# A change to a kernel

A Trainium2 kernel in Tile for eight cores. Each change is traced through the code before it is run; then its result is given, and at the end why.

## The inputs

From the reference program:

~~~python
D_MODEL = 2048
BATCH = 1
SEQ = 1024
DEPTH = 2
HEAD_DIM = 128
WIDTH_A = D_MODEL // 2
WIDTH_B = D_MODEL // 2
N_HEADS_A = WIDTH_A // HEAD_DIM
N_HEADS_B = WIDTH_B // HEAD_DIM
CHUNK = 128
Q_BLOCK = 128
SSM_WIDTH = D_MODEL // 2
SSM_GROUP = 16
SSM_GROUPS = SSM_WIDTH // SSM_GROUP
SSM_STATE = 64
EPS = 1e-6
DT_MIN = 1e-3
DT_MAX = 1e-1
kernel_name = "hybrid_sgu_stickbreak_s5_adaln"
_drawn_inputs = setup_float32
def setup_float32(seed: int = 0) -> dict:
    key = jax.random.key(0)
    ks = jax.random.split(key, 24)
    n_even = (DEPTH + 1) // 2
    n_odd = DEPTH // 2
    d = D_MODEL
    nrm = jax.random.normal
    w_in_ab_cols = 3 * WIDTH_A + 4 * WIDTH_B
    log_dt = jax.random.uniform(ks[20], (n_odd, SSM_GROUPS), minval=math.log(DT_MIN), maxval=math.log(DT_MAX))
    n_idx = jnp.arange(SSM_STATE, dtype=jnp.float32)
    return {
        "x": nrm(ks[0], (BATCH, SEQ, d)),
        "c": nrm(ks[1], (BATCH, d)),
        "ln_pre_g": 1.0 + 0.02 * nrm(ks[2], (DEPTH, d)),
        "ln_post_g": 1.0 + 0.02 * nrm(ks[3], (DEPTH, d)),
        "w_mod": nrm(ks[4], (DEPTH, d, 3 * d)) * d ** -0.5,
        "b_mod": 0.02 * nrm(ks[5], (DEPTH, 3 * d)),
        "w_in_ab": nrm(ks[6], (n_even, d, w_in_ab_cols)) * d ** -0.5,
        "w_out_ab": nrm(ks[7], (n_even, WIDTH_A + WIDTH_B, d)) * (WIDTH_A + WIDTH_B) ** -0.5,
        "sgu_norm_g": 1.0 + 0.02 * nrm(ks[8], (n_even, WIDTH_A)),
        "sgu_w": nrm(ks[9], (n_even, N_HEADS_A, CHUNK, CHUNK)) * CHUNK ** -0.5,
        "sgu_b": 1.0 + 0.02 * nrm(ks[10], (n_even, N_HEADS_A, CHUNK)),
        "w_in_ssm": nrm(ks[11], (n_odd, d, 2 * SSM_WIDTH)) * d ** -0.5,
        "w_out_ssm": nrm(ks[12], (n_odd, SSM_WIDTH, d)) * SSM_WIDTH ** -0.5,
        "lam_re": -0.5 + 0.01 * nrm(ks[13], (n_odd, SSM_GROUPS, SSM_STATE)),
        "lam_im": math.pi * n_idx + 0.01 * nrm(ks[14], (n_odd, SSM_GROUPS, SSM_STATE)),
        "b_re": nrm(ks[15], (n_odd, SSM_GROUPS, SSM_STATE, SSM_GROUP)) * (2 * SSM_GROUP) ** -0.5,
        "b_im": nrm(ks[16], (n_odd, SSM_GROUPS, SSM_STATE, SSM_GROUP)) * (2 * SSM_GROUP) ** -0.5,
        "c_re": nrm(ks[17], (n_odd, SSM_GROUPS, SSM_GROUP, SSM_STATE)) * (2 * SSM_STATE) ** -0.5,
        "c_im": nrm(ks[18], (n_odd, SSM_GROUPS, SSM_GROUP, SSM_STATE)) * (2 * SSM_STATE) ** -0.5,
        "d_skip": nrm(ks[19], (n_odd, SSM_WIDTH)),
        "log_dt": log_dt,
        "w_glu": nrm(ks[21], (n_odd, SSM_WIDTH, SSM_WIDTH)) * SSM_WIDTH ** -0.5,
        "b_glu": 0.02 * nrm(ks[22], (n_odd, SSM_WIDTH)),
    }
def setup_float32(seed=0):
    import zlib
    import numpy as np
    out = dict(_drawn_inputs(seed))
    spreads = {}
    factors = {'ln_pre_g': 2.723,
     'ln_post_g': 3.915,
     'sgu_norm_g': 144.712,
     'sgu_b': 86.394,
     'lam_re': 200.0,
     'b_glu': 8.0,
     'lam_im': 16.772,
     'b_re': 30.496,
     'b_im': 27.74,
     'c_re': 28.632,
     'c_im': 30.802,
     'log_dt': 21.604}
    for name, (base, spread) in spreads.items():
        noise = np.random.default_rng([zlib.crc32(name.encode()), seed]).standard_normal(out[name].shape)
        drawn = base * np.exp(spread * noise) if base else spread * noise
        out[name] = __import__('jax').numpy.asarray(drawn.astype(out[name].dtype))
    for name, factor in factors.items():
        out[name] = (out[name] * factor).astype(out[name].dtype)
    return out
def setup_inputs():
    return {k: jnp.asarray(v).astype(jnp.bfloat16) for k, v in setup_float32(0).items()}
~~~

## The kernel

This version passes the check below. Parts that the changes do not touch are left out, as marked.

~~~python
import math
import numpy as np
import ml_dtypes
import concourse.bass as bass
from concourse.libnrt import PhysicalAddress, get_dma_mask_from_physical, logical_to_physical_core_id
from concourse import mybir
BF = mybir.dt.bfloat16
F32 = mybir.dt.float32
A = mybir.AluOpType
AF = mybir.ActivationFunctionType
ds = bass.ds
GROUP = [list(range(8))]
EPS = 1e-6
TAP = None
OFF = {"gg1": 38.5, "yg": 30, "jr": 18, "yg2": 22, "junk": 26, "xn": 30, "xnT": 34, "fr": 0, "fk": 2.25, "sn": 4.5, "cs": 6.75, "mg": 9, "pwr": 9.25, "pwi": 9.5, "br_": 10.25, "bi_": 10.5, "tb": 10.75, "bb0": 11, "bb1": 11.5, "CT0": 12, "CT1": 12.5, "cm0": 13, "cm1": 14, "cm2": 15, "cm3": 16, "cn": 17, "bre": 17.5, "bim": 17.75, "WBn": 39.75, "qT": 0, "kT": 2, "vt": 4, "ga": 6, "gu": 6, "vh": 8, "sbz": 10, "mixa": 12, "mixb": 14, "sza": 16, "sg": 18, "keep": 19, "beta": 27, "Sx": 31, "w": 35.5, "wT": 37.5, "ra": 0, "rb": 2, "tt": 19, "dg": 21, "jk": 19, "jq": 16, "on_t": 22, "fs": 18, "xn1": 0, "h1": 4, "usend": 8, "urecv": 10, "sz": 12, "zsg": 14, "X": 16, "m4": 18, "n4": 18, "Xp": 22, "Gs": 26, "Hs": 28, "gsend": 30.5, "grecv": 32.5, "y2": 34.5, "gsz": 36.5, "sgl": 14, "jk2": 18}
W8 = ("core_a", "core_b", "hbm")
def input_shard_spec():
    s8 = (None, W8)
    return {
        "x": (None, W8, None),
        "sgu_norm_g": s8,
        "sgu_w": (None, W8, None, None),
# ... lines 23 to 32 left out
def _consts():
    i = np.arange(128)
    ident = np.eye(128)
    neg = np.where(i[None, :] >= i[:, None], -1e30, 0.0)
    tril = np.where(i[None, :] <= i[:, None], 1.0, 0.0)
    ints = np.broadcast_to(i[None, :], (128, 128))
    bd = np.where((i[:, None] // 64) == (np.arange(32)[None, :] // 16), 1.0, 0.0)
    return np.concatenate([ident, neg, tril, ints, bd], 1).astype(ml_dtypes.bfloat16)
def tap(nc, name, ap):
    if TAP is not None and name in TAP:
        d = nc.dram_tensor("tap_" + name, list(ap.shape), ap.dtype)
        nc.sync.dma_start(out=d[tuple(slice(None) for _ in ap.shape)], in_=ap)
def kernel(tc, ins, outs):
    nc = tc.nc
    PE, ACT, DVE, POOL, SP = nc.tensor, nc.scalar, nc.vector, nc.gpsimd, nc.sync
    out = outs[0]
    mm = PE.matmul
    cinl = nc.inline_tensor(_consts())
    KB = 1024
# ... lines 52 to 57 left out
    ):
        if True:
            def pst(shape=(128, 512), dt=F32):
                return ps.tile(list(shape), dt, name="ps", tag="ps")
            def bt(shape, off, name):
                return big.tile(shape, BF, name=name, offset=off)
            def ct(shape, dt, name):
                return cst.tile(shape, dt, name=name)
            def t1(shape, dt, name, bufs=1, o=None):
                return ph.tile(shape, dt, name=name, bufs=bufs, offset=int((OFF[name] if o is None else o) * KB))
            def fl(t):
                return t[:].rearrange("p a b -> p (a b)")
            def c2(t):
                return t.rearrange("p (R i) -> p R i", i=2)
# ... lines 72 to 77 left out
            rowA = ct([50, 128], BF, "rowA")
            rowL = ct([32, 128], BF, "rowL")
            rowB = ct([96, 128], BF, "rowB")
            ldt = ct([4, 2], BF, "ldt")
            ws = ct([128, 128], BF, "ws")
            wsT = ct([128, 128], BF, "wsT")
            brow = ct([128, 128], BF, "brow")
            bre = t1([128, 4, 16], BF, "bre")
            bim = t1([128, 4, 16], BF, "bim")
            cn = t1([128, 2, 2, 64], BF, "cn")
            def tiles_of(name):
                return ins[name][:, :].rearrange("l (k p) -> (l k) p", p=128)
            ACT.dma_start(out=rowC[:], in_=ins["c"][0].rearrange("(k p) -> k p", p=128))
            ACT.dma_start(out=cc_[:], in_=cinl[:, :])
# ... lines 92 to 94 left out
            small1 = [
                (rowA[0:32], tiles_of("ln_post_g")),
                (rowA[32:40], tiles_of("b_glu")),
                (rowA[40:41], ins["d_skip"][:, :]),
                (rowA[41:42], ins["sgu_norm_g"][:, :]),
                (rowA[42:46], ins["lam_re"][0].rearrange("(p g) n -> p (g n)", g=2)),
                (rowA[46:50], ins["lam_im"][0].rearrange("(p g) n -> p (g n)", g=2)),
            ]
            small2 = [
                (ldt[:], ins["log_dt"][0].rearrange("(p g) -> p g", g=2)),
                (ws[:], ins["sgu_w"][0, 0]),
                (cn[:, 0, 0, :], ins["c_re"][0].rearrange("g c n -> (g c) n")),
                (cn[:, 1, 0, :], ins["c_im"][0].rearrange("g c n -> (g c) n")),
            ]
            small3 = [
                (bre[:], ins["b_re"][0].rearrange("(p g) n c -> (g n) p c", g=2)),
                (bim[:], ins["b_im"][0].rearrange("(p g) n c -> (g n) p c", g=2)),
                (brow[:], ins["sgu_b"][0, 0].partition_broadcast(128)),
            ]
            ident, neg, tril = cc_[:, 0:128], cc_[:, 128:256], cc_[:, 256:384]
            ints, bdm = cc_[:, 384:512], cc_[:, 512:544]
            wm0 = bt([128, 16, 4, 128], 0, "wm0")
            wmsrc = [ins["w_mod"][l].rearrange("(k p) (s c) -> p k s c", p=128, s=3) for l in range(2)]
            for k4 in range(4):
                for sg in range(2):
                    SP.dma_start(
                        out=wm0[:, 4 * k4 : 4 * k4 + 4, 2 * sg : 2 * sg + 2, :].rearrange("p k i c -> p k (i c)"),
                        in_=wmsrc[0][:, 4 * k4 : 4 * k4 + 4, sg, ds(spid * 256, 256)],
                    )
            win = [bt([128, 4, 7, 128], 96 * KB + 7 * KB * q, f"win{q}") for q in range(4)]
            wsrc = ins["w_in_ab"][0].rearrange("(k p) (s c) -> p k s c", p=128, s=7)
            def load_win(q, segs):
                for s in segs:
                    SP.dma_start(out=win[q][:, :, s, :], in_=wsrc[:, 4 * q : 4 * q + 4, s, ds(spid * 128, 128)])
            def gate(ap):
                POOL.memset(ap, 0.0)
            nhalf = ct([128, 16], F32, "nhalf")
# ... lines 132 to 135 left out
            DVE.memset(ones[:], 1.0)
            def rstd_of(ss, n, name):
                w = ss.shape[1]
                ms = ct([128, w], F32, name + "_ms")
                r = ct([128, w], F32, name)
                DVE.tensor_scalar(ms[:], ss, 1.0 / n, EPS, A.mult, A.add)
                POOL.tensor_tensor(r[:], ms[:], nhalf[:, 0:w], A.pow)
                return r
            NP = [(0, 2), (2, 2), (4, 4), (8, 4), (12, 4)]
            hTt = [bt([128, 8, n, 128], 64 * KB + 2 * KB * k, f"hT{i}") for i, (k, n) in enumerate(NP)]
            def hv(kt):
                for i, (k, n) in enumerate(NP):
                    if k <= kt < k + n:
                        return hTt[i][:, :, kt - k, :]
# ... lines 150 to 165 left out
            for o_, i_ in small1 + small2:
                ACT.dma_start(out=o_, in_=i_)
            modg = ct([128, 8, 4], F32, "modg")
            pm = pst()
            def mod0(k0, k1):
                for kt in range(k0, k1):
                    for i in range(4):
                        mm(
                            pm[:, i : i + 1], wm0[:, kt, i, :], cond[:, kt : kt + 1],
                            start=(kt == 0 and i == 0), stop=(kt == 15), skip_group_check=True,
                        )
            mod0(0, 4)
            with tc.collective(replica_groups=GROUP, shared_outs=[h[:] for h in hTt] + [modg[:]], sems=6) as cc:
# ... lines 179 to 204 left out
                mod0(4, 16)
                mods = ct([128, 4], F32, "mods")
                DVE.tensor_copy(mods[:], pm[:, 0:4])
                KT = ct([128, 8, 128], BF, "KT")
# ... lines 209 to 211 left out
                def piece(q):
                    k, n = NP[q]
                    incs[q] = cc.remote_dma_broadcast_einops(
                        hTt[q][:].rearrange("p R k t -> p R (k t)"),
                        xnT[:, k : k + n, :].rearrange("p k t -> p (k t)"),
                        remote_sem=cc.sems[q], repeat="R p f -> S p R f",
                    )
                def wait(q):
                    cc.wait_inc(cc.sems[q], incs[q], acquire=[hTt[q][:]])
                def arrived(q):
                    POOL.tensor_copy(dum[0:1, q : q + 1], hTt[q][0:1, 0, 0, 0:1])
# ... lines 223 to 228 left out
                wait(0)
                cc.wait_inc(cc.sems[5], im, acquire=[modg[:]])
                arrived(0)
                piece(1)
# ... lines 233 to 246 left out
                wait(4)
                POOL.memset(KT[:], 0.0)
            for s in (6, 0, 2):
                for q in range(4):
# ... lines 251 to 258 left out
            WO = list(zip([8, 9, 10, 11, 12, 13, 14, 15, 0, 1, 2, 3, 4, 5, 6, 7],
                          [48, 52, 56, 60, 0, 4, 8, 12, 16, 20, 24, 28, 32, 36, 40, 44]))
            wout = {}
            for k, o in WO:
                wout[k] = bt([128, 2048], o * KB, f"wout{k}")
                SP.dma_start(out=wout[k][:], in_=ins["w_out_ab"][0, k * 128 : k * 128 + 128, :])
            tpa = pst((128, 1024), BF)
            PE.transpose(tpa[:, 0:50], rowA[0:50, :], ident[0:50, 0:50])
            DVE.tensor_copy(colA[:, 48:98], tpa[:, 0:50])
            DVE.tensor_tensor(ws[:], ws[:], tril, A.mult)
            tpw = pst((128, 1024), BF)
            PE.transpose(tpw[:, 0:128], ws[:], ident)
            DVE.tensor_copy(wsT[:], tpw[:, 0:128])
            dtc = ct([128, 4], F32, "dtc")
            ldx = ct([4, 2, 64], BF, "ldx")
            DVE.tensor_copy(ldx[:], ldt[:].unsqueeze(2).to_broadcast([4, 2, 64]))
            tpd = pst((128, 1024), BF)
            PE.transpose(tpd[:, 0:4], ldx[:].rearrange("p g n -> p (g n)"), ident[0:4, 0:4])
            DVE.tensor_copy(dtc[:], tpd[:, 0:4])
            ACT.activation(dtc[:], dtc[:], AF.Exp)
            for o_, i_ in small3:
                ACT.dma_start(out=o_, in_=i_)
            DVE.tensor_copy(cn[:, :, 1, :], cn[:, :, 0, :])
            CT = [ct([128, 4, 32], F32, f"CT{i}") for i in range(2)]
            for i in range(2):
                tpc = pst((128, 1024), BF)
                PE.transpose(tpc[:, 0:128], cn[:, i].rearrange("p a n -> p (a n)"), ident)
                DVE.tensor_tensor(
                    CT[i][:], tpc[:, 0:128].rearrange("p (q c) -> p q c", q=4),
                    bdm.unsqueeze(1).to_broadcast([128, 4, 32]), A.mult,
                )
# ... lines 290 to 294 left out
            def apply(k0, k1):
                for kt in range(k0, k1):
                    v = hv(kt)
                    DVE.tensor_scalar(v, v, G0[:, kt : kt + 1], sh0[:, kt : kt + 1], A.mult, A.add)
            CA = ct([128, 9, 2, 4, 32], BF, "CA")
# ... lines 300 to 322 left out
            def tables():
                lr, li = colA[:, 90:94], colA[:, 94:98]
                def s4(name, w=4):
                    return ct([128, w], F32, "s4" + name)
                lrdt, th, kk, rt, ft = s4("a"), s4("b"), s4("c"), s4("d"), s4("e")
                MAGIC = 12582912.0
                TWO_PI = 2.0 * math.pi
# ... lines 330 to 366 left out
                SC = TWO_PI * (1.0 - 3e-7)
# ... lines 368 to 395 left out
                def b16(t):
                    return t[:].unsqueeze(2).to_broadcast([128, 4, 16])
# ... lines 398 to 469 left out
            S_ = 1.0 / math.sqrt(128.0)
# ... lines 471 to 475 left out
            def silu_to(dst, p, nm):
                sg = t1([128, 512], BF, nm, 1 if nm == "sg" else 2)
                ACT.activation(sg[:], p[:], AF.Sigmoid)
                DVE.tensor_tensor(dst, p[:], sg[:], A.mult)
            def proj2(seg, hf, fin):
                p = pst()
                for kt in range(16):
                    mm(
                        p[:], win[kt // 4][:, kt % 4, seg, :], hv(kt)[:, 4 * hf : 4 * hf + 4, :],
                        start=(kt == 0), stop=(kt == 15),
                    )
                    if kt == 15:
                        fin(p)
                    if kt % 4 == 3:
                        yield
            def gelus(ps_):
                for hf in range(2):
                    ACT.activation(gu[:, 512 * hf : 512 * hf + 512], ps_[hf][:], AF.Gelu_apprx_tanh)
            def p2all():
                for hf in (1, 0):
                    yield from proj2(6, hf, lambda p, hf=hf: silu_to(sbz[:, 512 * hf : 512 * hf + 512], p, "sg"))
                au = []
                yield from proj2(0, 0, au.append)
                yield from proj2(0, 1, lambda p: gelus(au + [p]))
                for hf in range(2):
                    yield from proj2(2, hf, lambda p, hf=hf: silu_to(sza[:, 512 * hf : 512 * hf + 512], p, "sg"))
            p2 = p2all()
            def fill(n):
                for _ in range(n):
                    next(p2, None)
            st = {}
            def attn_z(i):
                L = (i + 1) * 128
                keep = t1([128, 1024], F32, "keep", 2)
                beta = t1([128, 1024], BF, "beta", 2)
                Sx = t1([128, 1026], BF, "Sx", 2)
                w = t1([128, 1024], BF, "w")
                st[i] = w
                for c0 in range(0, L, 512):
                    n = min(512, L - c0)
                    z = pst()
                    last = c0 + n == L
                    if last:
                        mm(z[:, n - 128 : n], ident, neg, start=True, stop=False, skip_group_check=True)
                    mm(z[:, 0:n], qT[:, i * 128 : i * 128 + 128], kT[:, c0 : c0 + n], start=not last, stop=True,
                       skip_group_check=True)
                    ACT.activation(keep[:, c0 : c0 + n], z[:, 0:n], AF.Sigmoid, scale=-S_)
                    ACT.activation(beta[:, c0 : c0 + n], z[:, 0:n], AF.Sigmoid, scale=S_)
                DVE.memset(Sx[:, L + 1 : L + 2], 1.0)
                DVE.tensor_tensor_scan(
                    Sx[:, 1 : L + 1][:, ::-1], keep[:, 0:L][:, ::-1], zero[:].to_broadcast([128, L]), 1.0, A.mult, A.add
                )
                DVE.tensor_tensor(w[:, 0:L], beta[:, 0:L], Sx[:, 2 : L + 2], A.mult)
            def attn_t(i):
                L = (i + 1) * 128
                w = st[i]
                wT = t1([128, 1024], BF, "wT")
                st[i] = wT
                tp = pst((128, 1024), BF)
                for kb in range(i + 1):
                    PE.transpose(tp[:, kb * 128 : kb * 128 + 128], w[:, kb * 128 : kb * 128 + 128], ident)
                ACT.copy(wT[:, 0:L], tp[:, 0:L])
            def attn_o(i):
                wT = st[i]
                o = pst()
                for kb in range(i + 1):
                    mm(o[:, 0:128], vt[:, kb, :], wT[:, kb * 128 : kb * 128 + 128], start=(kb == 0), stop=(kb == i))
                DVE.tensor_tensor(mixb[:, i, :], o[:, 0:128], sbz[:, i * 128 : i * 128 + 128], A.mult)
# ... lines 544 to 546 left out
            def sgu_a():
                for n in range(8):
                    jk = t1([128, 128], BF, "jk", 2)
                    DVE.scalar_tensor_tensor(
                        jk[:], ga[:, n, :], 1.0, ga[:, n, :], A.mult, A.mult, accum_out=ssv[:, n : n + 1]
                    )
                rsv = rstd_of(ssv[:], 128, "rsv")
                tts["r"] = rsv
            def sgu_b():
                rsv = tts["r"]
                for n in range(8):
                    DVE.tensor_scalar(vh[:, n, :], ga[:, n, :], rsv[:, n : n + 1], None, A.mult)
            def sgu_s(hf):
                s_ = pst()
                for j in range(4):
                    mm(s_[:, j * 128 : j * 128 + 128], vh[:, 4 * hf + j, :], wsT[:], start=(j == 0), stop=True,
                       skip_group_check=True)
                mv = mixa[:, 4 * hf : 4 * hf + 4, :]
                DVE.scalar_tensor_tensor(
                    mv, s_[:].rearrange("p (n t) -> p n t", n=4), colA[:, 89:90],
                    brow[:].unsqueeze(1).to_broadcast([128, 4, 128]), A.mult, A.add,
                )
            def mixa_mul(hf, t):
                mv = mixa[:, 4 * hf : 4 * hf + 4, :].rearrange("p n t -> p (n t)")
                DVE.tensor_tensor(mv, mv, t[:, 512 * hf : 512 * hf + 512], A.mult)
            modr = ct([128, 8], F32, "modr")
            modrg = ct([128, 8, 8], F32, "modrg")
            def mod_rest():
                pr = pst()
                for kt in range(16):
                    for i in range(8):
                        mm(
                            pr[:, i : i + 1], wmr[:, kt, i, :], cond[:, kt : kt + 1],
                            start=(kt == 0 and i == 0), stop=(kt == 15), skip_group_check=True,
                        )
                    if kt % 4 == 3:
                        yield
                DVE.tensor_copy(modr[:], pr[:, 0:8])
                with tc.collective(replica_groups=GROUP, shared_outs=[modrg[:]], sems=1) as cc:
                    ir = cc.remote_dma_broadcast_einops(
                        modrg[:], modr[:], remote_sem=cc.sems[0], repeat="R p f -> S p R f"
                    )
                    cc.wait_inc(cc.sems[0], ir, acquire=[modrg[:]])
            sgu_a()
            attn_z(7)
            attn_z(6)
            fill(6)
            sgu_b()
            mr = mod_rest()
            order = [7, 6, 5, 4, 3, 2, 1, 0]
            for n_, i in enumerate(order):
                attn_t(i)
                fill(1)
                attn_o(i)
                if n_ + 2 < 8:
                    attn_z(order[n_ + 2])
                if i in (6, 5, 4, 3):
                    next(mr)
                if i == 4:
                    sgu_s(0)
                    sgu_s(1)
                fill(1)
                if i == 3:
                    next(mr, None)
                if i == 1:
                    mixa_mul(0, gu)
                    mixa_mul(1, gu)
            for _ in p2:
                pass
            mixa_mul(0, sza)
            mixa_mul(1, sza)
            tap(nc, "mixb", mixb[:])
            tap(nc, "mixa", mixa[:])
            ra = t1([128, 8, 128], BF, "ra")
            rb = t1([128, 8, 128], BF, "rb")
            with tc.collective(replica_groups=GROUP, shared_outs=[rb[:], ra[:]], sems=2) as cc:
                ib = cc.remote_dma_broadcast_einops(rb[:], mixb[:], remote_sem=cc.sems[0], rearrange="R p S f -> S p R f")
                ia = cc.remote_dma_broadcast_einops(ra[:], mixa[:], remote_sem=cc.sems[1], rearrange="R p S f -> S p R f")
                cc.wait_inc(cc.sems[0], ib, acquire=[rb[:]])
                cc.wait_inc(cc.sems[1], ia, acquire=[ra[:]])
            wu = [bt([128, 1024], 64 * KB + 2 * KB * k, f"wu{k}") for k in range(16)]
            wz = [bt([128, 1024], 96 * KB + 2 * KB * k, f"wz{k}") for k in range(16)]
            gate(wu[0][0:1, 0:1])
            for k in range(16):
                SP.dma_start(out=wu[k][:], in_=ins["w_in_ssm"][0, k * 128 : k * 128 + 128, 0:1024])
            for k in range(16):
                SP.dma_start(out=wz[k][:], in_=ins["w_in_ssm"][0, k * 128 : k * 128 + 128, 1024:2048])
            gg = [ct([128, 2048], BF, "gg0"), t1([128, 2048], BF, "gg1")]
            sh1 = ct([128, 16], F32, "sh1")
# ... lines 636 to 638 left out
            DVE.tensor_tensor(G1[:], G1[:], colA[:, 32:48], A.mult)
            def gates(l, i0, b0):
                gc = ct([128, 16], F32, f"gc{l}")
                DVE.tensor_tensor(c2(gc[:]), modrg[:, :, i0 : i0 + 2], c2(colB[:, b0 : b0 + 16]), A.add)
                DVE.tensor_tensor(gc[:], gc[:], colA[:, 48 + 16 * l : 64 + 16 * l], A.mult)
                gch = ct([128, 16], BF, f"gch{l}")
                DVE.tensor_copy(gch[:], gc[:])
                for b4 in range(4):
                    pg = pst()
                    for j in range(4):
                        kt = 4 * b4 + j
                        mm(
                            pg[:, j * 128 : j * 128 + 128], gch[:, kt : kt + 1].to_broadcast([128, 128]), ident,
                            start=(j == 0), stop=True, skip_group_check=True,
                        )
                    ACT.copy(gg[l][:, 512 * b4 : 512 * b4 + 512], pg[:])
            yps = [pst() for _ in range(4)]
            WK = [k for k, o in WO]
            def lt0(k):
                return (ra if k < 8 else rb)[:, k % 8, :]
# ... lines 659 to 672 left out
            for b in range(4):
                c = slice(512 * b, 512 * b + 512)
                for n_, k in enumerate(WK[10:]):
                    mm(yps[b][:], lt0(k), wout[k][:, c], start=False, stop=(n_ == 5))
                jq = t1([128, 512], BF, "jq", 2)
                ACT.activation(jq[:], yps[b][:], AF.Square, accum_out=ssy[:, b : b + 1])
                DVE.tensor_tensor(yg[:, c], yps[b][:], gg[0][:, c], A.mult)
                jq = t1([128, 512], BF, "jq", 2)
                ACT.activation(jq[:], yg[:, c], AF.Square, accum_out=syy[:, b : b + 1])
                if b == 3:
                    sst = ct([128, 1], F32, "sst")
                    DVE.tensor_reduce(sst[:], ssy[:], mybir.AxisListType.X, A.add)
                    rsy0 = rstd_of(sst[:], 2048, "rsy0")
                jr = t1([128, 512], BF, "jr", 2)
                DVE.scalar_tensor_tensor(jr[:], yg[:, c], 2.0, x_sb[:, c], A.mult, A.mult, accum_out=sxy[:, b : b + 1])
# ... lines 688 to 696 left out
            h1 = t1([128, 16, 128], BF, "h1")
            pu = [pst() for _ in range(2)]
            gates(1, 6, 80)
            WB = ct([128, 8, 2, 128], BF, "WB")
            for h in range(2):
                tpx = pst((128, 1024), BF)
                for j in range(8):
                    PE.transpose(tpx[:, j * 128 : j * 128 + 128], WBn[:, 4 * h + j // 2, j % 2, :], ident)
                (DVE.tensor_copy if h else ACT.copy)(WB[:, 4 * h : 4 * h + 4].rearrange("p s i n -> p (s i n)"), tpx[:])
            def x1_chunk(b):
                c = slice(512 * b, 512 * b + 512)
                DVE.scalar_tensor_tensor(x1[:, c], yg[:, c], rsy0[:, 0:1], x_sb[:, c], A.mult, A.add)
                DVE.tensor_scalar(xn1[:, c], x1[:, c], rs1[:, 0:1], None, A.mult)
            tpy = {}
            def h1_t(b):
                tpy[b] = pst((128, 1024), BF)
                for j in range(4):
                    kt = 4 * b + j
                    PE.transpose(tpy[b][:, j * 128 : j * 128 + 128], xn1[:, kt * 128 : kt * 128 + 128], ident)
# ... lines 716 to 728 left out
            def u_chunk(b):
                for kt in range(4 * b, 4 * b + 4):
                    for m in range(8):
                        mm(
                            pu[m // 4][:, (m % 4) * 128 : (m % 4) * 128 + 128], wu[kt][:, m * 128 : m * 128 + 128],
                            h1[:, kt, :], start=(kt == 0 and m % 4 == 0), stop=(kt == 15), skip_group_check=True,
                        )
# ... lines 736 to 761 left out
            with tc.collective(replica_groups=GROUP, shared_outs=[urecv[:]], sems=1) as cc:
# ... lines 763 to 765 left out
                )
                cc.wait_inc(cc.sems[0], iu, acquire=[urecv[:]])
            wglu = bt([128, 8, 1024], 48 * KB, "wglu")
            wos = [bt([128, 2048], 4 * KB * k, f"wos{k}") for k in range(8)]
# ... lines 770 to 777 left out
            def zproj():
                for mp in range(2):
                    pz.append(pst())
                    for mj in range(4):
                        m = 4 * mp + mj
                        for kt in range(16):
                            mm(
                                pz[mp][:, mj * 128 : mj * 128 + 128], wz[kt][:, m * 128 : m * 128 + 128], h1[:, kt, :],
                                start=(kt == 0 and mj == 0), stop=(kt == 15), skip_group_check=True,
                            )
                        yield
            pk = pst()
            for p in range(4):
                for i in range(2):
                    mm(
                        pk[32 * p : 32 * p + 32, 0:256], bbh[i][:, p].rearrange("p g c -> p (g c)"), CA[:, 0:8, i, p, :],
                        start=(i == 0), stop=(i == 1), tile_position=(0, 32 * p), skip_group_check=True,
                    )
            for p in range(4):
                DVE.tensor_copy(
                    KT[32 * p : 32 * p + 32, :, 32 * p : 32 * p + 32],
                    pk[32 * p : 32 * p + 32, 0:256].rearrange("p (t c) -> p t c", t=8),
                )
            DVE.scalar_tensor_tensor(KT[:, 0, :], ident, colA[:, 88:89], KT[:, 0, :], A.mult, A.add)
            zp = zproj()
            next(zp)
            next(zp)
            next(zp)
            px = [pst() for _ in range(4)]
# ... lines 807 to 814 left out
            X = [t1([128, 4, 128], BF, f"X{i}", o=16 + i) for i in range(2)]
# ... lines 816 to 818 left out
            for _ in zp:
                pass
            zsg = []
            for mp in range(2):
# ... lines 823 to 827 left out
            Hs = t1([128, 2, 4, 130], BF, "Hs")
            POOL.memset(Hs[:, :, :, 0:1], 0.0)
            DVE.tensor_tensor(fl(m4[0]), fl(X[0]), fl(cosT), A.mult)
            DVE.tensor_tensor(fl(m4[1]), fl(X[1]), fl(sinT), A.mult)
# ... lines 832 to 864 left out
            def ca(i, b):
                for s in range(4 * b, 4 * b + 4):
                    for p in range(4):
                        mm(
                            py[b][32 * p : 32 * p + 32, (s % 4) * 128 : (s % 4) * 128 + 128],
                            CA[:, s + 1, i, p, :], Hs[:, i, p, 0:128],
                            start=False, stop=(i == 1), tile_position=(0, 32 * p), skip_group_check=True,
                        )
# ... lines 873 to 882 left out
            with tc.collective(replica_groups=GROUP, shared_outs=[grecv[:]], sems=1) as cc:
                ig = cc.remote_dma_broadcast_einops(
                    grecv[:], gsend[:], remote_sem=cc.sems[0], rearrange="R p S f -> S p R f"
                )
                cc.wait_inc(cc.sems[0], ig, acquire=[grecv[:]])
            gate(wos[3][0:1, 0:1])
            for k in range(3, 8):
                SP.dma_start(out=wos[k][:], in_=ins["w_out_ssm"][0, k * 128 : k * 128 + 128, :])
            fin = [bt([128, 8, 512], 64 * KB + 8 * KB * b, f"fin{b}") for b in range(4)]
            with tc.collective(replica_groups=GROUP, shared_outs=[f[:] for f in fin], sems=4) as cc:
# ... lines 893 to 912 left out
                for b in range(4):
# ... lines 914 to 916 left out
                    jq = t1([128, 512], BF, "jq", 2)
                    ACT.activation(jq[:], yp2[b][:], AF.Square, accum_out=ss2[:, b : b + 1])
                    DVE.tensor_tensor(yg2[:, c], yp2[b][:], gg[1][:, c], A.mult)
                sst2 = ct([128, 1], F32, "sst2")
                DVE.tensor_reduce(sst2[:], ss2[:], mybir.AxisListType.X, A.add)
                rsy1 = rstd_of(sst2[:], 2048, "rsy1")
                for b in range(4):
                    c = slice(512 * b, 512 * b + 512)
                    DVE.scalar_tensor_tensor(fs[b][:], yg2[:, c], rsy1[:, 0:1], x1[:, c], A.mult, A.add)
                def store(b, r0, r1, src):
                    SP.dma_start(
                        out=out[0, r0 * 128 : r1 * 128, 512 * b : 512 * b + 512].rearrange("(R p) f -> p R f", p=128),
                        in_=src,
                    )
                for arm in tc.SwitchCoreId([mybir.EngineType.Pool, mybir.EngineType.SP], n=128):
# ... lines 932 to 934 left out
                    if arm.logical % 8 == 0:
                        cc.wait_entry_barrier(synchronizes=[f[:] for f in fin])
                        total = sum(bin(m).count("1") for m in masks)
                        for b in range(4):
                            cc.wait_inc(cc.sems[b], total, acquire=[fin[b][:]])
                        for b in range(4):
                            store(b, 0, 1, fs[b][:].unsqueeze(1))
                            store(b, 1, 8, fin[b][:, 1:8, :])
                    else:
                        r = arm.logical % 8
                        to = PhysicalAddress.from_phys(phys[0])
# ... lines 946 to 951 left out
~~~

## The check

Each version is built for the chip and then run in the instruction-level simulator with its race detector on. The run must end, and the outputs must be finite and agree with the reference within bounds. A version can fail by a data race, a semaphore race, a deadlock, NaN or inf, wrong values, a read of memory that it has not written, or a refusal by the build. The simulator fills memory that was never written with NaN and refuses most reads of bytes that still belong to an earlier tile. Tile gives a tile its slot at its first write; tiles of one tag take their slots in the order in which the code first writes them, while other ready work may be reordered; a deadlock over slots is found when the kernel is built. The race detector takes semaphore waits and drains, with what follows from them, as order. Queue order serves between TensorE's matmuls and transposes, except in the row-tile case below; on another engine it does not order a compute instruction's write after an earlier compute instruction's read, whatever the distance. It also counts as data races, when nothing orders them, two engines on one PSUM bank and 32-partition quadrant, reads included; two matmuls from different row tiles of one tiling mode into one bank and quadrant; and two Pool instructions in which different Q7 cores both read or both write the same 16 partitions, the cores being counted from each operand's start partition. A wait on an engine's compute instruction covers its earlier compute instructions. Most reads of SBUF or PSUM bytes last written under another tensor's name are refused, padding included.

## Change 1, to the kernel above

~~~diff
--- before.py
+++ after.py
@@ -75,16 +75,15 @@
             spid = SP.partition_id()
             cc_ = ct([128, 544], BF, "consts")
             rowC = ct([16, 128], BF, "rowC")
-            rowA = ct([50, 128], BF, "rowA")
+            rowA = ct([42, 128], BF, "rowA")
             rowL = ct([32, 128], BF, "rowL")
             rowB = ct([96, 128], BF, "rowB")
-            ldt = ct([4, 2], BF, "ldt")
             ws = ct([128, 128], BF, "ws")
             wsT = ct([128, 128], BF, "wsT")
             brow = ct([128, 128], BF, "brow")
             bre = t1([128, 4, 16], BF, "bre")
             bim = t1([128, 4, 16], BF, "bim")
-            cn = t1([128, 2, 2, 64], BF, "cn")
+            cn = ct([128, 2, 2, 64], BF, "cn")
             def tiles_of(name):
                 return ins[name][:, :].rearrange("l (k p) -> (l k) p", p=128)
             ACT.dma_start(out=rowC[:], in_=ins["c"][0].rearrange("(k p) -> k p", p=128))
@@ -92,34 +91,38 @@
             nc.scalar.preload_act_table(AF.Sigmoid)
             ACT.dma_start(out=rowB[:], in_=tiles_of("b_mod"))
             ACT.dma_start(out=rowL[:], in_=tiles_of("ln_pre_g"))
+            lamr = ct([128, 4], BF, "lamr")
+            lami = ct([128, 4], BF, "lami")
+            ldt = ct([128, 4], BF, "ldt")
+            def cols(ap):
+                return ap.rearrange("(p g) n -> (g n) p", g=2)
             small1 = [
+                (lamr[:], cols(ins["lam_re"][0])),
+                (lami[:], cols(ins["lam_im"][0])),
+                (ldt[0:64], ins["log_dt"][0].rearrange("(p g) -> g p", g=2)[0].partition_broadcast(64)),
+                (ldt[64:128], ins["log_dt"][0].rearrange("(p g) -> g p", g=2)[1].partition_broadcast(64)),
+            ]
+            small2 = [
+                (bre[:], ins["b_re"][0].rearrange("(p g) n c -> (g n) p c", g=2)),
+                (bim[:], ins["b_im"][0].rearrange("(p g) n c -> (g n) p c", g=2)),
                 (rowA[0:32], tiles_of("ln_post_g")),
                 (rowA[32:40], tiles_of("b_glu")),
                 (rowA[40:41], ins["d_skip"][:, :]),
                 (rowA[41:42], ins["sgu_norm_g"][:, :]),
-                (rowA[42:46], ins["lam_re"][0].rearrange("(p g) n -> p (g n)", g=2)),
-                (rowA[46:50], ins["lam_im"][0].rearrange("(p g) n -> p (g n)", g=2)),
-            ]
-            small2 = [
-                (ldt[:], ins["log_dt"][0].rearrange("(p g) -> p g", g=2)),
                 (ws[:], ins["sgu_w"][0, 0]),
+                (brow[:], ins["sgu_b"][0, 0].partition_broadcast(128)),
                 (cn[:, 0, 0, :], ins["c_re"][0].rearrange("g c n -> (g c) n")),
                 (cn[:, 1, 0, :], ins["c_im"][0].rearrange("g c n -> (g c) n")),
-            ]
-            small3 = [
-                (bre[:], ins["b_re"][0].rearrange("(p g) n c -> (g n) p c", g=2)),
-                (bim[:], ins["b_im"][0].rearrange("(p g) n c -> (g n) p c", g=2)),
-                (brow[:], ins["sgu_b"][0, 0].partition_broadcast(128)),
             ]
             ident, neg, tril = cc_[:, 0:128], cc_[:, 128:256], cc_[:, 256:384]
             ints, bdm = cc_[:, 384:512], cc_[:, 512:544]
             wm0 = bt([128, 16, 4, 128], 0, "wm0")
             wmsrc = [ins["w_mod"][l].rearrange("(k p) (s c) -> p k s c", p=128, s=3) for l in range(2)]
-            for k4 in range(4):
+            for k8 in range(2):
                 for sg in range(2):
                     SP.dma_start(
-                        out=wm0[:, 4 * k4 : 4 * k4 + 4, 2 * sg : 2 * sg + 2, :].rearrange("p k i c -> p k (i c)"),
-                        in_=wmsrc[0][:, 4 * k4 : 4 * k4 + 4, sg, ds(spid * 256, 256)],
+                        out=wm0[:, 8 * k8 : 8 * k8 + 8, 2 * sg : 2 * sg + 2, :].rearrange("p k i c -> p k (i c)"),
+                        in_=wmsrc[0][:, 8 * k8 : 8 * k8 + 8, sg, ds(spid * 256, 256)],
                     )
             win = [bt([128, 4, 7, 128], 96 * KB + 7 * KB * q, f"win{q}") for q in range(4)]
             wsrc = ins["w_in_ab"][0].rearrange("(k p) (s c) -> p k s c", p=128, s=7)
@@ -163,8 +166,8 @@
             PE.transpose(tpc0[:, 0:16], rowC[:], ident[0:16, 0:16])
             ACT.activation(csg[:], tpc0[:, 0:16], AF.Sigmoid)
             DVE.tensor_tensor(cond[:], csg[:], tpc0[:, 0:16], A.mult)
-            for o_, i_ in small1 + small2:
-                ACT.dma_start(out=o_, in_=i_)
+            for o_, i_ in small1:
+                ACT.dma_start(out=o_, in_=i_, allow_slow_non_contiguous=True)
             modg = ct([128, 8, 4], F32, "modg")
             pm = pst()
             def mod0(k0, k1):
@@ -174,7 +177,6 @@
                             pm[:, i : i + 1], wm0[:, kt, i, :], cond[:, kt : kt + 1],
                             start=(kt == 0 and i == 0), stop=(kt == 15), skip_group_check=True,
                         )
-            mod0(0, 4)
             with tc.collective(replica_groups=GROUP, shared_outs=[h[:] for h in hTt] + [modg[:]], sems=6) as cc:
                 ss0t = ct([128, 1], F32, "ss0t")
                 DVE.tensor_tensor(ss0t[:], ss0[:, 0:1], ss0[:, 1:2], A.add)
@@ -202,7 +204,7 @@
                 P1 = ct([128, 16], F32, "P1")
                 DVE.tensor_scalar(P0[:], colB[:, 16:32], 1.0, None, A.add)
                 DVE.tensor_scalar(P1[:], colB[:, 64:80], 1.0, None, A.add)
-                mod0(4, 16)
+                mod0(0, 16)
                 mods = ct([128, 4], F32, "mods")
                 DVE.tensor_copy(mods[:], pm[:, 0:4])
                 KT = ct([128, 8, 128], BF, "KT")
@@ -262,31 +264,13 @@
             for k, o in WO:
                 wout[k] = bt([128, 2048], o * KB, f"wout{k}")
                 SP.dma_start(out=wout[k][:], in_=ins["w_out_ab"][0, k * 128 : k * 128 + 128, :])
-            tpa = pst((128, 1024), BF)
-            PE.transpose(tpa[:, 0:50], rowA[0:50, :], ident[0:50, 0:50])
-            DVE.tensor_copy(colA[:, 48:98], tpa[:, 0:50])
-            DVE.tensor_tensor(ws[:], ws[:], tril, A.mult)
-            tpw = pst((128, 1024), BF)
-            PE.transpose(tpw[:, 0:128], ws[:], ident)
-            DVE.tensor_copy(wsT[:], tpw[:, 0:128])
+            for o_, i_ in small2:
+                ACT.dma_start(out=o_, in_=i_)
+            POOL.tensor_copy(cn[:, :, 1, :], cn[:, :, 0, :])
+            POOL.tensor_tensor(ws[:], ws[:], tril, A.mult)
             dtc = ct([128, 4], F32, "dtc")
-            ldx = ct([4, 2, 64], BF, "ldx")
-            DVE.tensor_copy(ldx[:], ldt[:].unsqueeze(2).to_broadcast([4, 2, 64]))
-            tpd = pst((128, 1024), BF)
-            PE.transpose(tpd[:, 0:4], ldx[:].rearrange("p g n -> p (g n)"), ident[0:4, 0:4])
-            DVE.tensor_copy(dtc[:], tpd[:, 0:4])
-            ACT.activation(dtc[:], dtc[:], AF.Exp)
-            for o_, i_ in small3:
-                ACT.dma_start(out=o_, in_=i_)
-            DVE.tensor_copy(cn[:, :, 1, :], cn[:, :, 0, :])
+            ACT.activation(dtc[:], ldt[:], AF.Exp)
             CT = [ct([128, 4, 32], F32, f"CT{i}") for i in range(2)]
-            for i in range(2):
-                tpc = pst((128, 1024), BF)
-                PE.transpose(tpc[:, 0:128], cn[:, i].rearrange("p a n -> p (a n)"), ident)
-                DVE.tensor_tensor(
-                    CT[i][:], tpc[:, 0:128].rearrange("p (q c) -> p q c", q=4),
-                    bdm.unsqueeze(1).to_broadcast([128, 4, 32]), A.mult,
-                )
             sh0 = ct([128, 16], F32, "sh0")
             G0 = ct([128, 16], F32, "G0")
             DVE.tensor_tensor(c2(sh0[:]), modg[:, :, 0:2], c2(colB[:, 0:16]), A.add)
@@ -321,7 +305,7 @@
                 else:
                     DVE.tensor_tensor(dst[1], c0[:], c1[:], A.add)
             def tables():
-                lr, li = colA[:, 90:94], colA[:, 94:98]
+                lr, li = lamr[:], lami[:]
                 def s4(name, w=4):
                     return ct([128, w], F32, "s4" + name)
                 lrdt, th, kk, rt, ft = s4("a"), s4("b"), s4("c"), s4("d"), s4("e")
@@ -590,47 +574,67 @@
             sgu_a()
             attn_z(7)
             attn_z(6)
-            fill(6)
+            fill(4)
+            mr = mod_rest()
+            next(mr)
+            fill(1)
+            next(mr)
+            fill(1)
             sgu_b()
-            mr = mod_rest()
+            tpa = pst((128, 1024), BF)
+            PE.transpose(tpa[:, 0:42], rowA[:], ident[0:42, 0:42])
+            PE.transpose(tpa[:, 128:256], ws[:], ident)
+            for i in range(2):
+                PE.transpose(tpa[:, 256 + 128 * i : 384 + 128 * i], cn[:, i].rearrange("p a n -> p (a n)"), ident)
+            DVE.tensor_copy(colA[:, 48:90], tpa[:, 0:42])
+            DVE.tensor_copy(wsT[:], tpa[:, 128:256])
+            for i in range(2):
+                DVE.tensor_tensor(
+                    CT[i][:], tpa[:, 256 + 128 * i : 384 + 128 * i].rearrange("p (q c) -> p q c", q=4),
+                    bdm.unsqueeze(1).to_broadcast([128, 4, 32]), A.mult,
+                )
             order = [7, 6, 5, 4, 3, 2, 1, 0]
-            for n_, i in enumerate(order):
+            def block(n_, i):
                 attn_t(i)
                 fill(1)
                 attn_o(i)
                 if n_ + 2 < 8:
                     attn_z(order[n_ + 2])
-                if i in (6, 5, 4, 3):
+                if i in (7, 6):
                     next(mr)
                 if i == 4:
                     sgu_s(0)
                     sgu_s(1)
                 fill(1)
-                if i == 3:
+                if i == 6:
                     next(mr, None)
                 if i == 1:
                     mixa_mul(0, gu)
                     mixa_mul(1, gu)
-            for _ in p2:
-                pass
-            mixa_mul(0, sza)
-            mixa_mul(1, sza)
-            tap(nc, "mixb", mixb[:])
-            tap(nc, "mixa", mixa[:])
+            for n_ in range(6):
+                block(n_, order[n_])
+            wu = [bt([128, 1024], 64 * KB + 2 * KB * k, f"wu{k}") for k in range(16)]
+            wz = [bt([128, 1024], 96 * KB + 2 * KB * k, f"wz{k}") for k in range(16)]
             ra = t1([128, 8, 128], BF, "ra")
             rb = t1([128, 8, 128], BF, "rb")
             with tc.collective(replica_groups=GROUP, shared_outs=[rb[:], ra[:]], sems=2) as cc:
+                for n_ in range(6, 8):
+                    block(n_, order[n_])
                 ib = cc.remote_dma_broadcast_einops(rb[:], mixb[:], remote_sem=cc.sems[0], rearrange="R p S f -> S p R f")
+                cc.wait_inc(cc.sems[0], ib, acquire=[rb[:]])
+                for _ in p2:
+                    pass
+                mixa_mul(0, sza)
+                mixa_mul(1, sza)
                 ia = cc.remote_dma_broadcast_einops(ra[:], mixa[:], remote_sem=cc.sems[1], rearrange="R p S f -> S p R f")
-                cc.wait_inc(cc.sems[0], ib, acquire=[rb[:]])
                 cc.wait_inc(cc.sems[1], ia, acquire=[ra[:]])
-            wu = [bt([128, 1024], 64 * KB + 2 * KB * k, f"wu{k}") for k in range(16)]
-            wz = [bt([128, 1024], 96 * KB + 2 * KB * k, f"wz{k}") for k in range(16)]
             gate(wu[0][0:1, 0:1])
             for k in range(16):
                 SP.dma_start(out=wu[k][:], in_=ins["w_in_ssm"][0, k * 128 : k * 128 + 128, 0:1024])
             for k in range(16):
                 SP.dma_start(out=wz[k][:], in_=ins["w_in_ssm"][0, k * 128 : k * 128 + 128, 1024:2048])
+            tap(nc, "mixb", mixb[:])
+            tap(nc, "mixa", mixa[:])
             gg = [ct([128, 2048], BF, "gg0"), t1([128, 2048], BF, "gg1")]
             sh1 = ct([128, 16], F32, "sh1")
             G1 = ct([128, 16], F32, "G1")
@@ -670,21 +674,36 @@
             syy = ct([128, 4], F32, "syy")
             yg = t1([128, 2048], F32, "yg")
             x1 = ct([128, 2048], BF, "x1")
+            def sq_y(b):
+                jq = t1([128, 512], BF, "jq", 2)
+                ACT.activation(jq[:], yps[b][:], AF.Square, accum_out=ssy[:, b : b + 1])
+            def sq_yg(b):
+                jq = t1([128, 512], BF, "jq", 2)
+                ACT.activation(jq[:], yg[:, 512 * b : 512 * b + 512], AF.Square, accum_out=syy[:, b : b + 1])
+            def mul_yg(b):
+                c = slice(512 * b, 512 * b + 512)
+                DVE.tensor_tensor(yg[:, c], yps[b][:], gg[0][:, c], A.mult)
+            def dot_xy(b):
+                c = slice(512 * b, 512 * b + 512)
+                jr = t1([128, 512], BF, "jr", 2)
+                DVE.scalar_tensor_tensor(jr[:], yg[:, c], 2.0, x_sb[:, c], A.mult, A.mult, accum_out=sxy[:, b : b + 1])
             for b in range(4):
                 c = slice(512 * b, 512 * b + 512)
                 for n_, k in enumerate(WK[10:]):
                     mm(yps[b][:], lt0(k), wout[k][:, c], start=False, stop=(n_ == 5))
-                jq = t1([128, 512], BF, "jq", 2)
-                ACT.activation(jq[:], yps[b][:], AF.Square, accum_out=ssy[:, b : b + 1])
-                DVE.tensor_tensor(yg[:, c], yps[b][:], gg[0][:, c], A.mult)
-                jq = t1([128, 512], BF, "jq", 2)
-                ACT.activation(jq[:], yg[:, c], AF.Square, accum_out=syy[:, b : b + 1])
-                if b == 3:
-                    sst = ct([128, 1], F32, "sst")
-                    DVE.tensor_reduce(sst[:], ssy[:], mybir.AxisListType.X, A.add)
-                    rsy0 = rstd_of(sst[:], 2048, "rsy0")
-                jr = t1([128, 512], BF, "jr", 2)
-                DVE.scalar_tensor_tensor(jr[:], yg[:, c], 2.0, x_sb[:, c], A.mult, A.mult, accum_out=sxy[:, b : b + 1])
+                sq_y(b)
+                if b < 3:
+                    mul_yg(b)
+                    dot_xy(b)
+                if 0 < b < 3:
+                    sq_yg(b - 1)
+            sst = ct([128, 1], F32, "sst")
+            DVE.tensor_reduce(sst[:], ssy[:], mybir.AxisListType.X, A.add)
+            rsy0 = rstd_of(sst[:], 2048, "rsy0")
+            mul_yg(3)
+            sq_yg(2)
+            sq_yg(3)
+            dot_xy(3)
             sxyt = ct([128, 1], F32, "sxyt")
             syyt = ct([128, 1], F32, "syyt")
             ss1 = ct([128, 1], F32, "ss1")
@@ -696,13 +715,6 @@
             xn1 = t1([128, 2048], BF, "xn1")
             h1 = t1([128, 16, 128], BF, "h1")
             pu = [pst() for _ in range(2)]
-            gates(1, 6, 80)
-            WB = ct([128, 8, 2, 128], BF, "WB")
-            for h in range(2):
-                tpx = pst((128, 1024), BF)
-                for j in range(8):
-                    PE.transpose(tpx[:, j * 128 : j * 128 + 128], WBn[:, 4 * h + j // 2, j % 2, :], ident)
-                (DVE.tensor_copy if h else ACT.copy)(WB[:, 4 * h : 4 * h + 4].rearrange("p s i n -> p (s i n)"), tpx[:])
             def x1_chunk(b):
                 c = slice(512 * b, 512 * b + 512)
                 DVE.scalar_tensor_tensor(x1[:, c], yg[:, c], rsy0[:, 0:1], x_sb[:, c], A.mult, A.add)
@@ -786,21 +798,13 @@
                                 start=(kt == 0 and mj == 0), stop=(kt == 15), skip_group_check=True,
                             )
                         yield
-            pk = pst()
-            for p in range(4):
-                for i in range(2):
-                    mm(
-                        pk[32 * p : 32 * p + 32, 0:256], bbh[i][:, p].rearrange("p g c -> p (g c)"), CA[:, 0:8, i, p, :],
-                        start=(i == 0), stop=(i == 1), tile_position=(0, 32 * p), skip_group_check=True,
-                    )
-            for p in range(4):
-                DVE.tensor_copy(
-                    KT[32 * p : 32 * p + 32, :, 32 * p : 32 * p + 32],
-                    pk[32 * p : 32 * p + 32, 0:256].rearrange("p (t c) -> p t c", t=8),
-                )
-            DVE.scalar_tensor_tensor(KT[:, 0, :], ident, colA[:, 88:89], KT[:, 0, :], A.mult, A.add)
+            WB = ct([128, 8, 2, 128], BF, "WB")
+            for h in range(2):
+                tpx = pst((128, 1024), BF)
+                for j in range(8):
+                    PE.transpose(tpx[:, j * 128 : j * 128 + 128], WBn[:, 4 * h + j // 2, j % 2, :], ident)
+                (DVE.tensor_copy if h else ACT.copy)(WB[:, 4 * h : 4 * h + 4].rearrange("p s i n -> p (s i n)"), tpx[:])
             zp = zproj()
-            next(zp)
             next(zp)
             next(zp)
             px = [pst() for _ in range(4)]
@@ -816,6 +820,16 @@
             for p in range(4):
                 ACT.copy(X[0][:, p], px[p][:, 0:128])
                 DVE.tensor_copy(X[1][:, p], px[p][:, 128:256])
+            pk = pst()
+            for p in range(4):
+                for i in range(2):
+                    mm(
+                        pk[32 * p : 32 * p + 32, 0:256], bbh[i][:, p].rearrange("p g c -> p (g c)"), CA[:, 0:8, i, p, :],
+                        start=(i == 0), stop=(i == 1), tile_position=(0, 32 * p), skip_group_check=True,
+                    )
+            for _ in range(3):
+                next(zp)
+            gates(1, 6, 80)
             for _ in zp:
                 pass
             zsg = []
@@ -827,6 +841,12 @@
             Gs = [t1([128, 4, 128], BF, f"Gs{i}", o=26 + i) for i in range(2)]
             Hs = t1([128, 2, 4, 130], BF, "Hs")
             POOL.memset(Hs[:, :, :, 0:1], 0.0)
+            for p in range(4):
+                ACT.copy(
+                    KT[32 * p : 32 * p + 32, :, 32 * p : 32 * p + 32],
+                    pk[32 * p : 32 * p + 32, 0:256].rearrange("p (t c) -> p t c", t=8),
+                )
+            DVE.scalar_tensor_tensor(KT[:, 0, :], ident, colA[:, 88:89], KT[:, 0, :], A.mult, A.add)
             DVE.tensor_tensor(fl(m4[0]), fl(X[0]), fl(cosT), A.mult)
             DVE.tensor_tensor(fl(m4[1]), fl(X[1]), fl(sinT), A.mult)
             DVE.tensor_tensor(fl(Xp[0]), fl(m4[0]), fl(m4[1]), A.add)
@@ -916,10 +936,12 @@
                         mm(yp2[b][:], y2[:, kt, :], wos[kt][:, c], start=False, stop=(kt == 7))
                     jq = t1([128, 512], BF, "jq", 2)
                     ACT.activation(jq[:], yp2[b][:], AF.Square, accum_out=ss2[:, b : b + 1])
-                    DVE.tensor_tensor(yg2[:, c], yp2[b][:], gg[1][:, c], A.mult)
+                    if b < 3:
+                        DVE.tensor_tensor(yg2[:, c], yp2[b][:], gg[1][:, c], A.mult)
                 sst2 = ct([128, 1], F32, "sst2")
                 DVE.tensor_reduce(sst2[:], ss2[:], mybir.AxisListType.X, A.add)
                 rsy1 = rstd_of(sst2[:], 2048, "rsy1")
+                DVE.tensor_tensor(yg2[:, 1536:2048], yp2[3][:], gg[1][:, 1536:2048], A.mult)
                 for b in range(4):
                     c = slice(512 * b, 512 * b + 512)
                     DVE.scalar_tensor_tensor(fs[b][:], yg2[:, c], rsy1[:, 0:1], x1[:, c], A.mult, A.add)
@@ -939,6 +961,7 @@
                             cc.wait_inc(cc.sems[b], total, acquire=[fin[b][:]])
                         for b in range(4):
                             store(b, 0, 1, fs[b][:].unsqueeze(1))
+                        for b in range(4):
                             store(b, 1, 8, fin[b][:, 1:8, :])
                     else:
                         r = arm.logical % 8
~~~

### Trace

1. Diff in order.
- rowA shrinks from 50 to 42 rows; `cn` goes from phase offset 17 KB to `cst`; new [128,4] `lamr`, `lami`, `ldt`; small1/2/3 regrouped.
- wm0 loads: four k-groups become two.
- `mod0(0, 4)` merges into `mod0(0, 16)` inside the collective.
- rowA, ws and cn transposes move after `sgu_b()` into one bank, `tpa`; their Pool preparations stay early; `dtc` comes straight from `ldt`.
- `lr, li` become `lamr`, `lami`.
- mod_rest is advanced; the last two attention blocks and the rest of p2 enter the ra/rb collective; wu/wz are declared earlier.
- Square and multiply work on yps is regrouped; gates(1), WB and pk move; the KT copies go to ACT; `yg2` chunk 3 and the stores are reordered.

2. Do the new loads keep the old values? Old: row p of rowA[42:46] held (g n), transposed into column 90+p. New: `"(p g) n -> (g n) p"`. For 8x64 elements, g steps 64 and n steps 1, so (g n) is one run of 128, and p steps 128. Entry [g*64+n, p] is the same element. For `ldt`, `"(p g) -> g p"` gives [2,4]; `[0]` broadcast goes to partitions 0–63 and `[1]` to 64–127, which is what ldx expanded. All 128 partitions are written before `ACT.activation(dtc[:], ldt[:], AF.Exp)`. The short runs cost descriptors: at most 512 elements, far below the 65,535 per engine that the Trainium skill's DMA page sets.

3. Does any reader still want colA 90:98? The printed ones were `lr, li`, now replaced. Columns 88 (d_skip, row 40) and 89 (sgu_norm_g, row 41) still come from `colA[:, 48:90]`. Their printed readers, sgu_s at i == 4, gates, and the KT diagonal, all come after the new write. bf16 `lamr` holds the exact input values. How tables uses them is partly left out.

4. wm0: k8 = 0 covers 0:8, k8 = 1 covers 8:16, with sg filling i 0:2 and 2:4; every element is written once. `mod0(0, 16)` starts only at kt = 0, i = 0; columns 1–3 find clear bits and overwrite, and later kt add. The bank is not interleaved with another group.

5. `tpa` is 1024 bf16, 2 KiB, one bank. Transposes fill 0:42, 128:256, 256:384 and 384:512. Could one damage another? The Trainium skill's PSUM page says a 2-byte transpose clears bits but not data, and pairs slots in aligned words; the counts 42 and 128 are even and the starts aligned. Nothing accumulates here. The DVE reads follow under Tile's dependencies on the tile. `rowA[:]` is 42 rows with ident 42x42, a matching shape.

6. Pool work: `POOL.tensor_copy(cn[:, :, 1, :], cn[:, :, 0, :])` and the ws mask touch SBUF only, all operands starting at partition 0. Each core stays on its own 16 partitions. With `cn` moved out of 17–17.5 KB, sza at 16–18 KB shares no bytes with it.

7. Is CT read before its new write? The printed lines show the new writer after `sgu_b()`, and `CA` declared much earlier. The code that fills CA from CT is not printed (cmul and tables are partly left out). That place stays open and gives no finding.

8. mod_rest by hand: yields at kt 3, 7, 11, 15. Two `next(mr)` before the blocks, one at i = 7, one at i = 6, then `next(mr, None)` at i = 6 copies modr and runs the modrg collective. That ends before the ra/rb collective opens at n_ = 6, so they do not nest. `pr` holds one bank through those steps, while z, tp, o and p tiles each have a consumer that does not depend on pr.

9. p2 has 6x4 = 24 yields. Fills before the blocks: 4+1+1 = 6; blocks give 16; two remain, drained by `for _ in p2`. gelus fires at yield 16, in block n_ = 4. gu shares 6 KB with ga, whose last reader `sgu_b` is earlier. mixa_mul(gu) at i = 1 comes after yield 19, so gu is complete. sza's second half is finished by the drain before `mixa_mul(1, sza)`.

10. ra and rb lie at 0 and 2 KB, over qT and kT. Do the blocks inside the collective still read those? attn_z(order[n_+2]) runs last at n_ = 5, for i = 0. At n_ = 6 and 7 the guard `n_ + 2 < 8` is false. So only w, wT, vt, sbz and the mix tiles are touched inside, and qT/kT can be released before entry. No slot cycle.

11. Could the early `cc.wait_inc(cc.sems[0], ib, ...)` block ia? Every core sends ib before this wait, and the data that ib sends, mixb, is completed by block i = 0. The semaphores are distinct and the order is the same on all cores. rb and ra are acquired before lt0 reads them.

12. wu/wz are only declared earlier; the first write is still `gate(wu[0][0:1, 0:1])` or the loads after the collective, so hTt and win readers in p2 precede in code.

13. yps: ssy columns 0–3 are all written before the reduce; mul_yg(0..3), sq_yg(0..3) and dot_xy(0..3) each occur once. sq_yg(b) follows mul_yg(b) every time: 0 and 1 in the loop, 2 and 3 after `mul_yg(3)`. ACT and DVE reads of one yps bank are both Tile-tracked.

14. gg1 at 38.5–42.5 KB overlaps WBn, which starts at 39.75 KB. Does the move break this? The new code reads WBn into tpx before gates(1) first writes gg1, so the release comes first.

15. PSUM order there: tpx0, tpx1, pz0, px0–3, pk, pz1, pg0–3. After the X copies free px, live banks are pz0, pz1, pk and rotating pg; ACT copies drain pg. zproj yields 8: 2 + 3 + the remaining 3. Were there eight banks in the pool, five would remain for pg. No later instruction is needed to free a px.

16. KT: `ACT.copy` reads pk and writes SBUF, both starting at 32p, legal for ScalarE. pk's four column tiles sit in separate quadrants, each group opened with i = 0 and closed with i = 1. KT was zeroed by Pool and its diagonal STT comes after the copies. No later use of KT is printed.

17. Tail: `yg2[:, 1536:2048]` is written before the fs loop reads chunk 3. Stores write the same rows and columns, only ordered differently.

18. The printed changes close. The riskiest new access is the attention work inside the collective whose landing tiles lie over qT/kT, closed by `if n_ + 2 < 8`. The residual risk is the unprinted reader of CT, which would be a read of unwritten bytes if it preceded the new writer. The forecast is a pass.

Verdict before the run: it passes the check (chance of passing: 68 in 100).

### Result

The version passed the check.

## Why change 1 passed

A near version read memory that it had not written, or went out of bounds:

~~~text
concourse.bass_interp.WorkerFailure: Worker process crashed during simulation: 2 (exit code 1), 4 (exit code 1), 5 (exit code 1), 6 (exit code 1), 7 (exit code 1)
Worker 2 raised RuntimeError: Attempt to read data for sbuf tensor cn_124 (id: 17) accessed memory that's uninitialized
(The other workers' errors are in this exception's `raised`, and on stderr.)
~~~

From that version to this one:

~~~diff
--- before.py
+++ after.py
@@ -249,6 +249,4 @@
                 wait(4)
                 POOL.memset(KT[:], 0.0)
-                POOL.tensor_copy(cn[:, :, 1, :], cn[:, :, 0, :])
-                POOL.tensor_tensor(ws[:], ws[:], tril, A.mult)
             for s in (6, 0, 2):
                 for q in range(4):
@@ -269,4 +267,6 @@
             for o_, i_ in small2:
                 ACT.dma_start(out=o_, in_=i_)
+            POOL.tensor_copy(cn[:, :, 1, :], cn[:, :, 0, :])
+            POOL.tensor_tensor(ws[:], ws[:], tril, A.mult)
             dtc = ct([128, 4], F32, "dtc")
             ACT.activation(dtc[:], ldt[:], AF.Exp)
~~~

The easiest place to break was the Pool preparation of `cn` and `ws`. The change issues `small2` late, next to the `w_out_ab` loads, and `small2` holds the only loads of `cn[:, 0, 0, :]`, `cn[:, 1, 0, :]` and `ws[:]`. What keeps it right is that `for o_, i_ in small2:` with its `ACT.dma_start` stands before `POOL.tensor_copy(cn[:, :, 1, :], cn[:, :, 0, :])` and the `tril` product. Tile takes a read's dependency from writes already traced, so each Pool read waits for its loads.

The near version had the two Pool lines after `POOL.memset(KT[:], 0.0)`, ahead of that loop. No load of `cn` had been traced there, so nothing could make the copy wait. Worker 2 stopped with "sbuf tensor cn_124 (id: 17) accessed memory that's uninitialized". The `tril` product on `ws` had the same fault by the code, but the message shown names only `cn`.

The kernel before the change issued `small1 + small2` before the collective, well ahead of the DVE copy and product. The deciding rule, writer before reader in code order, comes from the code and Tile's dependency tracking; the message confirms it.

On a chip. No chip run of this version is shown, and a pass in the simulator leaves that open.

The trace in hindsight. The forecast was right. No step's conclusion is false, but two of its lists are. Step 3 counts `gates` among the readers of columns 88 and 89, while `gates` reads `colA` columns 48 to 79. Step 10 says that only w, wT, vt, sbz and the mix tiles are touched inside the collective, while `fill(1)` and the drain also run p2 there, on `win`, `hTt`, `sg` and `sza`, and `mixa_mul` reads `gu` and `sza`; none of these touches qT or kT, so its conclusion stands. The nearest step to the risk is step 6, which closed the Pool lines on partitions and cores only and never asked whether the `small2` loads precede them. Step 18 therefore named qT/kT as the riskiest access; step 10's check of it is sound. Recounted: 24 p2 yields, 22 taken before the drain; four `next(mr)` plus `next(mr, None)`; zproj 2 + 3 + 3 = 8. Steps 3 and 7 rested on left-out lines for `tables` and CT's reader, and step 15 on an assumed eight banks. The pass settles, for the simulator, that no unwritten CT was read and, at the build, that the PSUM slots sufficed.

To carry over. When a change moves loads later and their preparation to another engine, check for each prepared tile that the load's `dma_start` comes earlier in the code than the first read; Tile orders a read only after writes already traced.
